# A change to a kernel

A Trainium2 kernel in raw Bass. Each change is traced through the code before it is run; then its result is given, and at the end why.

## The inputs

From the reference program:

~~~python
D_MODEL = 1024
BATCH = 1
SEQ = 512
DEPTH = 2
GRID_W = 64
CTX_LEN = 256
HEAD_DIM = 64
NA_HEADS = 4
NA_WIN_R = 8
NA_WIN_C = 16
NA_QCB = 16
NA_BAND = 32
FNET_GROUPS = 4
FNET_GROUP_DIM = 64
SWA_HEADS = 4
SWA_KV_HEADS = 2
SWA_WINDOW = 128
SWA_BLOCK = 128
HGRN_HEADS = 4
HGRN_DK = 64
HGRN_DV = 64
HGRN_CHUNK = 64
ROPE_THETA = 10000.0
EPS = 1e-6
W_A = NA_HEADS * HEAD_DIM
W_B = FNET_GROUPS * FNET_GROUP_DIM
W_C = SWA_HEADS * HEAD_DIM
W_C_KV = SWA_KV_HEADS * HEAD_DIM
W_DK = HGRN_HEADS * HGRN_DK
W_DV = HGRN_HEADS * HGRN_DV
D_MIX = W_A + W_B + W_C + W_DV
IN_SPLITS = (W_A, W_A, W_A, W_B, W_C, W_C_KV, W_C_KV, W_DK, W_DK, W_DK, W_DV, W_DV)
D_IN = sum(IN_SPLITS)
D_FF = -(-8 * D_MODEL // (3 * 256)) * 256
kernel_name = "hybrid_natten_fnet_swa_hgrn2_dit"
F32 = jnp.float32
_drawn_inputs = setup_inputs
def setup_inputs(seed: int = 0) -> dict:
    key = jax.random.key(seed)
    ks = jax.random.split(key, 20)
    nrm = lambda k, shape, s: jax.random.normal(k, shape, F32) * s
    return {
        'x': nrm(ks[0], (BATCH, SEQ, D_MODEL), 1.0),
        'c': nrm(ks[1], (BATCH, D_MODEL), 1.0),
        'ctx': nrm(ks[2], (BATCH, CTX_LEN, D_MODEL), 1.0),
        'c_ctx': nrm(ks[3], (D_MODEL,), 1.0),
        'w_ada': nrm(ks[4], (DEPTH, D_MODEL, 6 * D_MODEL), 0.5 * D_MODEL ** -0.5),
        'b_ada': nrm(ks[5], (DEPTH, 6 * D_MODEL), 0.02),
        'g_pre_mix': 1.0 + nrm(ks[6], (DEPTH, D_MODEL), 0.1),
        'g_post_mix': 1.0 + nrm(ks[7], (DEPTH, D_MODEL), 0.1),
        'g_pre_ffn': 1.0 + nrm(ks[8], (DEPTH, D_MODEL), 0.1),
        'g_post_ffn': 1.0 + nrm(ks[9], (DEPTH, D_MODEL), 0.1),
        'w_in': nrm(ks[10], (DEPTH, D_MODEL, D_IN), D_MODEL ** -0.5),
        'w_out': nrm(ks[11], (DEPTH, D_MIX, D_MODEL), D_MIX ** -0.5),
        'na_rpb': nrm(ks[12], (DEPTH, NA_HEADS, 2 * NA_WIN_R - 1, 2 * NA_WIN_C - 1), 0.2),
        'w_fnet': nrm(ks[13], (DEPTH, W_B, W_B), W_B ** -0.5),
        'swa_sink': nrm(ks[14], (DEPTH, SWA_HEADS), 1.0),
        'hgrn_lb_logits': nrm(ks[15], (2, DEPTH, W_DK), 1.0),
        'hgrn_norm_g': 1.0 + nrm(ks[16], (DEPTH, W_DV), 0.1),
        'w_ffn_in': nrm(ks[17], (DEPTH, D_MODEL, 2 * D_FF), D_MODEL ** -0.5),
        'w_ffn_out': nrm(ks[18], (DEPTH, D_FF, D_MODEL), D_FF ** -0.5),
    }
def setup_inputs(seed=0):
    import zlib
    import numpy as np
    out = dict(_drawn_inputs(seed))
    spreads = {}
    factors = {'na_rpb': 8.0, 'swa_sink': 8.0, 'hgrn_lb_logits': 3.341}
    for name, (base, spread) in spreads.items():
        noise = np.random.default_rng([zlib.crc32(name.encode()), seed]).standard_normal(out[name].shape)
        drawn = base * np.exp(spread * noise) if base else spread * noise
        out[name] = __import__('jax').numpy.asarray(drawn.astype(out[name].dtype))
    for name, factor in factors.items():
        out[name] = (out[name] * factor).astype(out[name].dtype)
    return out
~~~

## The kernel

This version passes the check below. Parts that the changes do not touch are left out, as marked.

~~~python
from contextlib import ExitStack
import numpy as np
import concourse.bass as bass
from concourse import mybir
from concourse.alu_op_type import AluOpType as ALU
ACT = mybir.ActivationFunctionType
AX_X = mybir.AxisListType.X
F32 = mybir.dt.float32
F32R = mybir.dt.float32r
U8 = mybir.dt.uint8
P = 128
D = 1024
NC = D // P
LAT, CTX = 512, 256
TOK = LAT + CTX
DEPTH = 2
DFF = 2816
GRID_W, ROWS = 64, LAT // 64
# ... lines 19 to 23 left out
N_PROJ, N_PROJ_CTX = 22, 12
# ... lines 25 to 28 left out
FFN_CHUNKS = (8, 8, 6)
RING = 3
N_OUT = NC
SH1, SC1, GT1, SH2, SC2, GT2 = (NC * i for i in range(6))
N_ADA = 6 * NC
ADA_FIRST = (SC1 + NC) // 2
G_PRE_MIX, G_POST_MIX, G_PRE_FFN, G_POST_FFN = range(4)
RPB_W = 64
RPB_PAD = 16
BAND = 32
BAND0 = (0, 8, 24, 32)
LEVELS = 7
ROOT_TABLES = "natural_log_exp_and_others"
# ... lines 42 to 47 stand in the diff
    g += N_PROJ // 2
    at["wout"] = g
    g += N_OUT // 2
    for p, kc in enumerate(FFN_CHUNKS):
# ... lines 52 to 57 left out
N_PAIRS = tile_counts(DEPTH - 1)["end"]
# ... lines 59 to 80 left out
def pieces(T):
    return ((0, HALF, 0), (HALF, TOK, 512)) if T == TOK else ((0, LAT, 0),)
def product_of(bank, T):
    return bank[:].rearrange("p (b t) -> p b t", b=2)[:, :, 0:HALF] if T == TOK else bank[:, 0:LAT]
def as_product(row, T):
    return row.rearrange("p (b t) -> p b t", b=2) if T == TOK else row
def attention_plan(kind, layer):
    return [(True, t) for t in range(4)] + ([(False, t) for t in range(2)] if layer < DEPTH - 1 else [])
def hybrid_kernel(nc, xT, cvec, wstream, adaT, badaT, gT, rpb, wf, sink, lbT, hgT, dftL, dftC, dftD, rotm,
                  rope, swamask, namask, lvmask, sqc, out):
    with ExitStack() as ctx:
        def sem(name):
            return ctx.enter_context(nc.semaphore(name))
# ... lines 94 to 98 left out
        def at(name, shape, dt, base, off=0):
            return nc.alloc_sbuf_tensor_at(name, shape, dt, offset=base + off)
        CH = TOK * 4
# ... lines 102 to 106 left out
        h_hi = at("h_hi", [P, NC, TOK], F32R, r_h)
        h_lo = at("h_lo", [P, NC, TOK], F32R, r_h, NC * CH)
        u_t = at("u_t", [P, N_PROJ, TOK], F32, r_big)
        u_at = r_big
        hid_hi = at("hid_hi", [P, 8, TOK], F32R, r_big)
        hid_lo = at("hid_lo", [P, 8, TOK], F32R, r_big, 8 * CH)
        sq = at("sq", [P, 2, TOK], F32, r_big, 16 * CH)
        tmp = at("tmp", [P, 2, TOK], F32, r_big, 18 * CH)
        lnms = at("lnms", [P, TOK], F32, r_big, 20 * CH)
        rstd = at("rstd", [P, TOK], F32, r_big, 21 * CH)
        f_t = at("f_t", [P, NC, TOK], F32, r_f)
# ... lines 118 to 130 left out
        ones, ident, blockones = consts[:, 0], consts[:, 1], consts[:, 2]
# ... lines 132 to 135 left out
        col_sh = small("col_sh", [P, NC, 2])
        col_sc = small("col_sc", [P, NC, 2])
        col_gs = small("col_gs", [P, NC, 2])
        col_gg = small("col_gg", [P, NC, 2])
        eps_c = small("eps_c", [P, 1])
# ... lines 141 to 148 left out
        nb = small("nb", [P, 3, 2])
# ... lines 150 to 189 left out
        psum = ctx.enter_context(nc.psum_tensor("psum", [P, 4096], F32))
        ps = [psum[:, 1024 * i:1024 * i + 1024] for i in range(4)]
# ... lines 192 to 195 left out
        w_hi_done, w_lo_done = sem("w_hi_done"), sem("w_lo_done")
        blk_done = sem("block_product_done")
        bank_free = [sem(f"block_bank_free{u}") for u in range(2)]
        hid_hi_done, hid_lo_done = sem("hid_hi_done"), sem("hid_lo_done")
        ada_ld = [sem(f"ada_loaded{u}") for u in range(2)]
        ada_done, ada_copied = sem("ada_products_done"), sem("ada_copied")
# ... lines 202 to 204 left out
        s_out = sem("output_stored")
        consts_done = sem("small_consts_done")
        dve_chain, act_chain, pool_chain = sem("dve_chain"), sem("act_chain"), sem("pool_chain")
        sq_sum = sem("squares_summed")
        ada_0_ld = [sem(f"ada_first_loaded{k}") for k in range(ADA_FIRST)]
        ada_0_done = sem("ada_first_done")
        sq_ready, sq_used = sem("squares_ready"), sem("squares_used")
        rstd_ready = sem("rstd_ready")
# ... lines 213 to 218 stand in the diff
        at_ld, rope_ld = sem("swa_masks_loaded"), sem("rope_tables_loaded")
        na_ld = [sem(f"na_bias_loaded{u}") for u in range(2)]
        na_mask = sem("na_mask_loaded")
        na_bias, na_st = sem("na_bias_ready"), sem("na_block_staged")
        at_pre, at_pre_c = sem("attention_v_transposed"), sem("attention_v_copied")
# ... lines 224 to 242 left out
        TP = [tile_counts(l) for l in range(DEPTH)]
        full = [l < DEPTH - 1 for l in range(DEPTH)]
        width = [TOK if f else LAT for f in full]
        MIXERS = 3
        MIX_ORDER = (6, 7, 0, 1, 4, 5, 2, 3)
# ... lines 248 to 283 left out
        LEVEL_AT = [0, 0] + [TOK - (TOK >> i) for i in range(1, LEVELS)]
        def tile_source(k):
            for l in range(DEPTH):
                b = k - 2 * TP[l]["proj"]
# ... lines 288 to 293 stand in the diff
        @block.sync
        def _(sp):
            for v in range(2):
                sp.dma_start(c_b[:, v], bass.AP(cvec.tensor, v * D, [[0, P], [1, D]])).then_inc(s_cin, 16)
# ... lines 298 to 308 left out
            def bias_table(l, cb):
                if cb >= 2:
                    sp.wait_ge(na_bias, 4 * l + cb - 1)
                for rq in range(ROWS):
                    off = (l * 15 + 7 - rq) * 4 * RPB_W + BAND0[cb] - 16 * cb + RPB_PAD
                    src = bass.AP(rpb.tensor, off, [[1, 16], [RPB_W, 4 * ROWS], [1, BAND]])
                    dst = na_r[16 * rq:16 * rq + 16, cb % 2].rearrange("p (n c) -> p n c", c=BAND)
# ... lines 316 to 325 left out
            first = RING
            for l in range(DEPTH):
# ... lines 328 to 331 left out
                sp.wait_ge(blk_done, first_out)
                sp.dma_start(sw_m[:], swamask).then_inc(at_ld, 16)
                for cb in range(2, 4):
                    bias_table(l, cb)
# ... lines 336 to 345 stand in the diff
                for q in range(p0, p0 + n):
                    for u in range(2):
                        pool.wait_ge(ada_done, 4 * q + (2 * u - 1))
                        pool.dma_start(ada_w[:, u], adaT[2 * ADA_ORDER[q] + (2 * ADA_FIRST + u)]).then_inc(ada_ld[u], 16)
            chain = [0]
            def link(ins):
# ... lines 352 to 366 stand in the diff
                half = xT.rearrange("(k c p) t -> k p c t", k=2, p=P)[k]
                pool.dma_start(x[:, NC // 2 * k:NC // 2 * (k + 1)], half).then_inc(x_ld[k], 16)
# ... lines 369 to 375 left out
            for l in range(DEPTH):
# ... lines 377 to 407 left out
                pool.wait_ge(mix_done, MIXERS * l + 3)
                tp, T = TP[l], width[l]
# ... lines 410 to 419 stand in the diff
            def link(ins):
                chain[0] += 1
                ins.then_inc(act_chain, 1)
                act.wait_ge(act_chain, chain[0])
            def split_hi(k):
                if k < N_TILES:
                    act.wait_ge(raw_ld[k % RING], 16 * (k // RING + 1))
# ... lines 427 to 433 stand in the diff
                    act.activation(as_product(dst[:, b0 + b, 0:T], T), product_of(ps[b % 2], T), ACT.Copy)\
                       .then_inc(bank_free[b % 2], 1)
            def project(l, b):
# ... lines 437 to 448 stand in the diff
                    for k in range(NC):
                        if k == NC // 2 and b < N_PROJ - 2:
                            split_hi(g0 + b + 2)
                        for _ in range(STEPS[l][b][k]):
                            next(steps)
                    project(l, b)
                    if b >= N_PROJ - 2:
                        split_hi(g0 + b + 2)
                    if PROJ_ORDER[b] == GD + 1:
                        act.preload_act_table_set(ROOT_TABLES)
            def recurrence(l):
# ... lines 460 to 489 left out
                for p in range(2):
                    act.wait_ge(hg_a[p], 8 * l + 8)
                    act.wait_ge(hg_m[p], 7 * l + 7)
                    for diag in range(2):
                        for g in range(2):
                            r, at0 = slice(64 * g, 64 * g + 64), 64 * (g if diag else 1 - g)
                            src = hd[p][r] if diag else ps[2 + p][r, :].rearrange("p (h t) -> p h t", h=2)
# ... lines 497 to 512 left out
                for p in range(2):
                    act.wait_ge(hg_ms[p], l + 1)
                    link(act.activation(hms[:, 0:T], ps[2 + p][:, 0:T], ACT.Ln, bias=eps_c[:, 0:1], scale=1.0 / HD))
                    link(act.activation(hkt[p][:, 1, 0:T], hms[:, 0:T], ACT.Exp, scale=-0.5))
                    act.sem_inc(hg_rs[p], 1)
                    yield
# ... lines 519 to 533 stand in the diff
                    act.activation(hid_hi[:, i, 0:T], tmp[:, 1, 0:T], ACT.Copy).then_inc(hid_hi_done, 1)
            nsq, nn = [0], [0]
            def mean_square(src, T, ready):
                for c in range(NC):
                    ready(c)
                    if nsq[0] >= 2:
                        act.wait_ge(sq_used, nsq[0] - 1)
                    act.activation(sq[:, c % 2, 0:T], src[:, c, 0:T], ACT.Square).then_inc(sq_ready, 1)
                    nsq[0] += 1
                inverse_root(T)
            def inverse_root(T):
# ... lines 545 to 554 stand in the diff
                    for lo, hi, v in STREAMS[:2 if T == TOK else 1]:
                        act.wait_ge(scaled, nn[0] + 1)
                        nn[0] += 1
                        act.activation(h_hi[:, c, lo:hi], tmp[:, c % 2, lo:hi], ACT.Identity,
                                       bias=col_sh[:, c, v:v + 1]).then_inc(hhi_ready, 1)
            def attention(l):
# ... lines 561 to 564 left out
                for s in range(U + 2):
# ... lines 566 to 572 left out
                    if s < U:
                        n = key_count(*tiles[s // 2])
                        last = KEYS + (s >= s_swa)
# ... lines 576 to 591 left out
            for l in range(DEPTH):
                tp, T = TP[l], width[l]
                if l == 0:
                    act.wait_ge(s_in, 16 * 6)
                    act.wait_ge(consts_done, 1)
# ... lines 597 to 604 stand in the diff
                    act.wait_ge(fn_a, sum(width[:l]) // P + j + 1)
                    act.activation(fn_ab[:, j], ps[j % 2][:, 0:512], ACT.Copy).then_inc(fn_abe, 1)
# ... lines 607 to 637 stand in the diff
                    pe.wait_ge(bank_free[u], g0 + 1)
                for n, k in enumerate(order):
                    ready(n)
                    for u in range(2):
# ... lines 642 to 661 stand in the diff
                        mm = passes(2 * g0 + b, k, h_hi, h_lo, block_width(l, PROJ_ORDER[b]), k == 0, k == NC - 1)
                        if k == NC - 1:
                            mm.then_inc(blk_done, 1)
                        for _ in range(STEPS[l][b][k]):
                            next(steps)
            nsq = [0]
            def mean_square(T):
                for c in range(NC):
                    pe.wait_ge(sq_ready, nsq[0] + 1)
                    for lo, hi, _ in STREAMS[:2 if T == TOK else 1]:
                        mm = pe.matmul(ps[2][:, lo:hi], ones, sq[:, c % 2, lo:hi], start=c == 0, stop=c == NC - 1)
# ... lines 673 to 686 stand in the diff
                done = sum(width[:l]) // P
# ... lines 688 to 740 left out
            def attention(l):
# ... lines 742 to 744 left out
                def scores(s):
                    kind, lat, i = tiles[s // 2]
                    L = local_keys(kind)
# ... lines 748 to 899 left out
            hh = [0]
            def chunks_split(parts):
                base = hh[0]
                hh[0] += NC * parts
                return lambda k: pe.wait_ge(hlo_ready, base + (k + 1) * parts)
            for l in range(DEPTH):
# ... lines 906 to 927 stand in the diff
            def link(ins):
                chain[0] += 1
                ins.then_inc(dve_chain, 1)
                dve.wait_ge(dve_chain, chain[0])
            def split_lo(k):
                if k < N_TILES:
                    dve.wait_ge(w_hi_done, k + 1)
                    dve.tensor_tensor(w_lo[:, k % RING].rearrange("p c n -> p (c n)"), raw[:, k % RING],
                                      w_hi[:, k % RING].rearrange("p c n -> p (c n)").bitcast(F32), ALU.subtract)\
                       .then_inc(w_lo_done, 1)
            def ada_pair(q):
                l, ql = (ADA_ORDER[q] + ADA_FIRST) // (N_ADA // 2), (ADA_ORDER[q] + ADA_FIRST) % (N_ADA // 2)
                dve.wait_ge(ada_copied, q + 1)
                for u in range(2):
                    dve.wait_ge(ada_ld[u], 16 * q + 16)
                    for v in range(2):
                        dve.wait_ge(ada_done, 4 * q + (2 * u + v + 1))
                        dve.tensor_tensor_reduce(ps[3][:], ada_w[:, u], c_b[:, v], 1.0, 0.0, ALU.mult, ALU.add,
                                                 ada_t[:, u, v:v + 1]).then_inc(ada_done, 1)
# ... lines 947 to 968 stand in the diff
                    dve.wait_ge(hid_hi_done, i + (q0 + 1))
                    dve.tensor_tensor(as_product(tmp[:, 1, 0:T], T), as_product(tmp[:, 0, 0:T], T), product_of(ps[1], T),
                                      ALU.mult).then_inc(bank_free[1], 1)
                    split_lo(k + 3)
# ... lines 973 to 980 stand in the diff
            def gain(l, which):
                return gcol[:, l, which].unsqueeze(2).to_broadcast([P, NC, 2])
            nrs, nhi, nlo, nm, nx = [0], [0], [0], [0], [0]
            def pre_norm(l, sh, sc, g, T):
# ... lines 985 to 989 left out
                st = STREAMS[:2 if T == TOK else 1]
                for c in range(NC + 1):
# ... lines 992 to 997 left out
                    if c:
                        for lo, hi, v in st:
                            nhi[0] += 1
                            nlo[0] += 1
                            dve.wait_ge(hhi_ready, nhi[0])
                            dve.scalar_tensor_tensor(h_lo[:, c - 1, lo:hi], tmp[:, (c - 1) % 2, lo:hi],
# ... lines 1004 to 1027 stand in the diff
                dve.wait_ge(na_ld[cb % 2], 16 * ROWS * (2 * l + cb // 2 + 1))
                for h in range(4):
# ... lines 1030 to 1032 left out
                    ins = dve.scalar_tensor_tensor(v, r, 1.0 / SCALE, m, ALU.mult, ALU.add)
# ... lines 1034 to 1137 left out
            def level_masks():
                dve.wait_ge(hg_ld, 16)
                for g in range(2):
                    r, t = slice(64 * g, 64 * g + 64), slice(64 * g, 64 * g + 64)
                    dve.tensor_tensor(hmask[r], hmask_f[r, 0:LEVELS - 1, t], hmask_f[r, LEVELS:2 * LEVELS - 1, t], ALU.add)\
                       .then_inc(hg_mc, 1)
                link(dve.tensor_tensor(ident64[:], ident[:, 0:64], ident[:, 64:128], ALU.add))
                dve.wait_ge(hg_mc, 2)
# ... lines 1146 to 1152 stand in the diff
                    level_masks()
                steps = recurrence(l)
                for b in range(N_ALONE, N_PROJ):
                    for k in range(NC):
                        if k == NC // 2:
                            split_lo(2 * g0 + b + 2)
                        for _ in range(STEPS[l][b][k]):
                            next(steps)
            def recurrence(l):
# ... lines 1162 to 1185 left out
                for p in range(2):
# ... lines 1187 to 1195 left out
                    for d in range(2):
                        ins = dve.tensor_tensor(hq[p][:, 1 - d, 0:T], u_t[:, QD + p, 0:T],
# ... lines 1198 to 1259 left out
            def gate_bounds():
# ... lines 1261 to 1263 left out
                for j in range(2):
                    ins = dve.tensor_tensor(lbt[:, j], lbc[:, :, j], lb[:], ALU.subtract)
# ... lines 1266 to 1283 left out
            for u in range(2):
                dve.wait_ge(w_hi_done, u + 1)
                dve.tensor_tensor(w_lo[:, u].rearrange("p c n -> p (c n)"), raw[:, u],
                                  w_hi[:, u].rearrange("p c n -> p (c n)").bitcast(F32), ALU.subtract)\
                   .then_inc(w_lo_done, 1)
            dve.wait_ge(s_in, 16 * 6)
            for k in range(2):
                dve.wait_ge(x_ld[k], 16)
# ... lines 1292 to 1301 stand in the diff
                for u in range(2):
                    dve.wait_ge(bank_free[u], tp["wout"] + 1)
                attention(l)
                for n, c in enumerate(MIX_ORDER):
# ... lines 1306 to 1308 left out
                    nlo[0] += 1
                    dve.wait_ge(hhi_ready, nhi[0])
                    dve.tensor_tensor(h_lo[:, c, 0:T], f_t[:, c, 0:T], h_hi[:, c, 0:T].bitcast(F32),
# ... lines 1312 to 1331 stand in the diff
    t[:, :w.shape[0] // P] = w.reshape(-1, P, P).transpose(1, 0, 2)
    return t.reshape(P, NC * P)
def _weight_stream(w_in, w_out, w_ffn_in, w_ffn_out):
    tiles = []
    swa = np.r_[0:64, 128:192, 64:128, 192:256] + 8 * P
    cols = [range(P * b, P * b + P) for b in (2, 3, 4, 5, 10, 11, 14, 15, 16, 17, 18, 19, 0, 1, 6, 7)]
# ... lines 1338 to 1342 left out
        for kc in FFN_CHUNKS:
# ... lines 1344 to 1359 left out
    first = d % 32 < 16
# ... lines 1361 to 1412 left out
~~~

## The check

Each version is built for the chip and then run in the instruction-level simulator with its race detector on. The run must end, and the outputs must be finite and agree with the reference within bounds. A version can fail by a data race, a semaphore race, a deadlock, NaN or inf, wrong values, a read of memory that it has not written, or a refusal by the build. The simulator fills memory that was never written with NaN and refuses most reads of bytes that still belong to an earlier tile.

## Change 1, to the kernel above

~~~diff
--- before.py
+++ after.py
@@ -42,6 +42,9 @@
 KEYS = 640
 STREAMS = ((0, LAT, 0), (LAT, TOK, 1))
 HALF = TOK // 2
+TAIL, HEAD = 3, 3
+def norm_parts(T):
+    return ((LAT, TOK, 1, 512), (0, LAT, 0, 0)) if T == TOK else ((0, T // 2, 0, 0), (T // 2, T, 0, 512))
 def tile_counts(layer):
     g = layer * 49
     at = {"proj": g}
@@ -213,6 +216,7 @@
         scaled = sem("scaled_ready")
         hhi_ready, hlo_ready = sem("h_hi_ready"), sem("h_lo_ready")
         x_upd, pn_m = sem("x_updated"), sem("post_norm_scaled")
+        tail_done, tail_free = sem("tail_first_part_done"), sem("tail_first_part_free")
         mix_done = sem("mixer_done")
         fn_ld, fn_a, fn_abe = sem("fnet_loaded"), sem("fnet_channels"), sem("fnet_channels_copied")
         fn_t, fn_te, fn_o = sem("fnet_tokens"), sem("fnet_tokens_copied"), sem("fnet_out")
@@ -288,6 +292,10 @@
                 if 0 <= b < N_PROJ:
                     return k - b + PROJ_ORDER[b]
             return k
+        def tail_bank(j):
+            return ps[(1, 0, 3)[j]]
+        def head_bank(j):
+            return ps[3] if j == HEAD - 1 else ps[j % 2]
         STEPS = [steps_after(l) for l in range(DEPTH)]
         def first_units(k):
             return ada_0[0][:, 2 * k:2 * k + 2] if k < 6 else ada_0[1][:, 2 * k - 12:2 * k - 10]
@@ -336,10 +344,11 @@
                 first = first_out + RING
             stream(first, N_TILES)
             outT = out.rearrange("(c p) t -> p c t", p=P)
-            for c in range(0, NC, 2):
-                sp.wait_ge(x_upd, 2 * DEPTH * NC - NC + c + 2)
-                sp.dma_start(outT[:, c:c + 2], x[:, c:c + 2, 0:LAT]).then_inc(s_out, 16)
-            sp.wait_ge(s_out, 16 * NC // 2)
+            for p, (lo, hi, _, _) in enumerate(norm_parts(LAT)):
+                for c in range(0, NC, 2):
+                    sp.wait_ge(x_upd, 2 * NC * (2 * DEPTH - 1) + NC * p + c + 2)
+                    sp.dma_start(outT[:, c:c + 2, lo:hi], x[:, c:c + 2, lo:hi]).then_inc(s_out, 16)
+            sp.wait_ge(s_out, 16 * NC)
         @block.gpsimd
         def _(pool):
             def ada_loads(p0, n):
@@ -352,15 +361,25 @@
                 chain[0] += 1
                 ins.then_inc(pool_chain, 1)
                 pool.wait_ge(pool_chain, chain[0])
+            def square(b, lo, hi):
+                f = f_t[:, b, lo:hi]
+                link(pool.tensor_tensor(sq[:, 1 if b == 0 else 0, lo:hi], f, f, ALU.mult))
+                if b:
+                    link(pool.tensor_tensor(sq[:, 1, lo:hi], sq[:, 1, lo:hi], sq[:, 0, lo:hi], ALU.add))
             def squares(g0, b0, n, T):
-                for b in range(b0, min(b0 + n, N_OUT - 1)):
+                for b in range(b0, min(b0 + n, N_OUT - TAIL)):
                     pool.wait_ge(bank_free[b % 2], g0 + b // 2 + 2)
-                    f = f_t[:, b, 0:T]
-                    link(pool.tensor_tensor(sq[:, 1 if b == 0 else 0, 0:T], f, f, ALU.mult))
-                    if b:
-                        link(pool.tensor_tensor(sq[:, 1, 0:T], sq[:, 1, 0:T], sq[:, 0, 0:T], ALU.add))
-                    if b == N_OUT - 2:
-                        pool.sem_inc(sq_sum, 1)
+                    square(b, 0, T)
+            def tail_squares(g0, T, nb):
+                for p, (lo, hi, _, _) in enumerate(norm_parts(T)):
+                    for j in range(TAIL - 1):
+                        b = N_OUT - TAIL + j
+                        if p == 0:
+                            pool.wait_ge(tail_free, TAIL * nb + j + 1)
+                        else:
+                            pool.wait_ge(bank_free[b % 2], g0 + b // 2 + 2)
+                        square(b, lo, hi)
+                    pool.sem_inc(sq_sum, 1)
             pool.dma_start(consts[:], sqc.rearrange("k p n -> p k n")).then_inc(s_in, 16)
             pool.wait_ge(ada_0_ld[0], 16)
             for k in range(2):
@@ -410,10 +429,13 @@
                 if l == 0:
                     ada_loads(11, 1)
                     squares(tp["wout"], 0, N_OUT, T)
+                    tail_squares(tp["wout"], T, 2 * l)
                     ada_loads(12, 28)
                 else:
                     squares(tp["wout"], 0, N_OUT, T)
+                    tail_squares(tp["wout"], T, 2 * l)
                 squares(tp["out", len(FFN_CHUNKS) - 1], 0, N_OUT, T)
+                tail_squares(tp["out", len(FFN_CHUNKS) - 1], T, 2 * l + 1)
         @block.scalar
         def _(act):
             chain = [0]
@@ -427,7 +449,7 @@
                     act.activation(w_hi[:, k % RING].rearrange("p c n -> p (c n)"), raw[:, k % RING], ACT.Copy)\
                        .then_inc(w_hi_done, 1)
             def copy_phase(g0, n, dst, b0, T):
-                for b in range(2 * n):
+                for b in range(n):
                     k = 2 * g0 + b
                     split_hi(k + 2)
                     act.wait_ge(blk_done, k + 1)
@@ -437,12 +459,13 @@
                 blk = PROJ_ORDER[b]
                 T = block_width(l, blk)
                 act.wait_ge(blk_done, 2 * TP[l]["proj"] + b + 1)
-                act.activation(as_product(u_t[:, blk, 0:T], T), product_of(ps[b % 2], T),
+                act.activation(as_product(u_t[:, blk, 0:T], T), product_of(head_bank(b) if l else ps[b % 2], T),
                                ACT.Silu if blk >= QD else ACT.Copy).then_inc(bank_free[b % 2], 1)
             def projections(l):
                 g0 = 2 * TP[l]["proj"]
                 for b in range(N_ALONE):
-                    split_hi(g0 + b + 2)
+                    if l == 0 or b + 2 >= HEAD:
+                        split_hi(g0 + b + 2)
                     project(l, b)
                 steps = recurrence(l)
                 for b in range(N_ALONE, N_PROJ):
@@ -519,15 +542,16 @@
                 for _ in range(7):
                     yield
             def splits_only(g0, n):
-                for b in range(2 * n):
+                for b in range(n):
                     split_hi(2 * g0 + b + 2)
-            def ffn_in(g0, n, T):
+            def ffn_in(g0, n, T, head):
                 for i in range(n):
                     k = 2 * (g0 + i)
-                    split_hi(k + 2)
+                    if i or not head:
+                        split_hi(k + 2)
                     act.wait_ge(blk_done, k + 1)
                     act.wait_ge(bank_free[1], i + (g0 + 1))
-                    act.activation(as_product(tmp[:, 0, 0:T], T), product_of(ps[0], T), ACT.Silu)\
+                    act.activation(as_product(tmp[:, 0, 0:T], T), product_of(head_bank(2 * i) if head else ps[0], T), ACT.Silu)\
                        .then_inc(bank_free[0], 1)
                     split_hi(k + 3)
                     act.wait_ge(bank_free[1], i + (g0 + 2))
@@ -545,10 +569,66 @@
                 act.wait_ge(sq_used, nsq[0])
                 link(act.activation(lnms[:, 0:T], ps[2][:, 0:T], ACT.Ln, bias=eps_c[:, 0:1], scale=1.0 / D))
                 act.activation(rstd[:, 0:T], lnms[:, 0:T], ACT.Exp, scale=-0.5).then_inc(rstd_ready, 1)
-            def late_mean_square(T):
-                act.activation(lnms[:, 0:T], f_t[:, NC - 1, 0:T], ACT.Square).then_inc(sq_ready, 1)
-                nsq[0] += 1
-                inverse_root(T)
+            def part_root(part):
+                lo, hi, _, at0 = part
+                act.wait_ge(sq_used, nsq[0])
+                link(act.activation(lnms[:, lo:hi], ps[2][:, at0:at0 + hi - lo], ACT.Ln, bias=eps_c[:, 0:1], scale=1.0 / D))
+                act.activation(rstd[:, lo:hi], lnms[:, lo:hi], ACT.Exp, scale=-0.5).then_inc(rstd_ready, 1)
+            def norm_by_parts(g0, T, nb, evict, pre):
+                parts = norm_parts(T)
+                end = g0 + N_OUT // 2 + 1
+                def copied(p, j):
+                    if not evict:
+                        return
+                    b = N_OUT - TAIL + j
+                    lo, hi, _, at0 = parts[p]
+                    if p == 0:
+                        act.wait_ge(tail_done, TAIL * nb + j + 1)
+                    else:
+                        act.wait_ge(blk_done, 2 * g0 + b + 1)
+                    act.activation(f_t[:, b, lo:hi], tail_bank(j)[:, at0:at0 + hi - lo], ACT.Copy)\
+                       .then_inc(bank_free[b % 2] if p else tail_free, 1)
+                def post_root(p):
+                    lo, hi, _, _ = parts[p]
+                    if p == 0:
+                        act.wait_ge(tail_free, TAIL * nb + TAIL)
+                    else:
+                        for u in range(2):
+                            act.wait_ge(bank_free[u], end)
+                    act.activation(lnms[:, lo:hi], f_t[:, NC - 1, lo:hi], ACT.Square).then_inc(sq_ready, 1)
+                    nsq[0] += 1
+                    part_root(parts[p])
+                def pre_root(p):
+                    lo, hi, _, _ = parts[p]
+                    for c in range(NC if pre else 0):
+                        act.wait_ge(x_upd, 2 * NC * nb + NC * p + c + 1)
+                        act.wait_ge(sq_used, nsq[0] - 1)
+                        act.activation(sq[:, c % 2, lo:hi], x[:, c, lo:hi], ACT.Square).then_inc(sq_ready, 1)
+                        nsq[0] += 1
+                    if pre:
+                        part_root(parts[p])
+                def normed_hi(p, c0, c1):
+                    lo, hi, v, _ = parts[p]
+                    for c in range(c0, c1 if pre else c0):
+                        act.wait_ge(scaled, nn[0] + 1)
+                        nn[0] += 1
+                        act.activation(h_hi[:, c, lo:hi], tmp[:, c % 2, lo:hi], ACT.Identity,
+                                       bias=col_sh[:, c, v:v + 1]).then_inc(hhi_ready, 1)
+                for j in range(TAIL):
+                    copied(0, j)
+                post_root(0)
+                pre_root(0)
+                copied(1, 0)
+                split_hi(2 * (g0 + N_OUT // 2))
+                normed_hi(0, 0, NC // 2)
+                copied(1, 1)
+                normed_hi(0, NC // 2, NC)
+                split_hi(2 * (g0 + N_OUT // 2) + 1)
+                copied(1, 2)
+                post_root(1)
+                split_hi(2 * (g0 + N_OUT // 2) + 2)
+                pre_root(1)
+                normed_hi(1, 0, NC)
             def pre_norm(T, ready):
                 mean_square(x, T, ready)
                 for c in range(NC):
@@ -597,8 +677,6 @@
                     pre_norm(TOK, lambda c: act.wait_ge(x_ld[2 * c // NC], 16))
                     act.wait_ge(consts_done, 2)
                     act.activation(lbt[:], lbt[:], ACT.Exp).then_inc(consts_done, 1)
-                else:
-                    pre_norm(TOK, lambda c: act.wait_ge(x_upd, 2 * l * NC - NC + c + 1))
                 projections(l)
                 attention(l)
                 for j in range(T // P):
@@ -607,31 +685,76 @@
                 for n, c in enumerate(MIX_ORDER):
                     act.wait_ge(mix_done, MIXERS * l + (2 if n < NC - 2 else 3))
                     act.activation(h_hi[:, c, 0:T], f_t[:, c, 0:T], ACT.Copy).then_inc(hhi_ready, 1)
-                copy_phase(tp["wout"], N_OUT // 2, f_t, 0, T)
-                act.wait_ge(bank_free[0], tp["wout"] + N_OUT // 2 + 1)
-                act.wait_ge(bank_free[1], tp["wout"] + N_OUT // 2 + 1)
-                late_mean_square(T)
-                pre_norm(T, lambda c: act.wait_ge(x_upd, 2 * l * NC + c + 1))
+                copy_phase(tp["wout"], N_OUT - TAIL, f_t, 0, T)
+                split_hi(2 * tp["wout"] + N_OUT - 1)
+                norm_by_parts(tp["wout"], T, 2 * l, True, True)
                 for p, kc in enumerate(FFN_CHUNKS):
-                    ffn_in(tp["in", p], kc, T)
+                    ffn_in(tp["in", p], kc, T, p == 0)
                     if p == len(FFN_CHUNKS) - 1:
                         act.preload_act_table_set(ROOT_TABLES)
                     if p == 0:
-                        copy_phase(tp["out", p], N_OUT // 2, f_t, 0, T)
+                        copy_phase(tp["out", p], N_OUT, f_t, 0, T)
                     else:
-                        splits_only(tp["out", p], N_OUT // 2)
-                act.wait_ge(bank_free[0], tp["end"] + 1)
-                act.wait_ge(bank_free[1], tp["end"] + 1)
-                late_mean_square(T)
+                        splits_only(tp["out", p], N_OUT if p < len(FFN_CHUNKS) - 1 else N_OUT - TAIL + 1)
+                norm_by_parts(tp["out", len(FFN_CHUNKS) - 1], T, 2 * l + 1, False, full[l])
         @block.tensor
         def _(pe):
             def passes(tile, k, rhs_hi, rhs_lo, T, begin, end):
-                u, slot = tile % 2, tile % RING
+                return passes_into(ps[tile % 2], tile, k, rhs_hi, rhs_lo, pieces(T), begin, end)
+            def passes_into(bank, tile, k, rhs_hi, rhs_lo, tokens, begin, end):
+                slot = tile % RING
                 for w, r, first, last in ((w_hi, rhs_hi, begin, False), (w_hi, rhs_lo, False, False),
                                           (w_lo, rhs_hi, False, end)):
-                    for lo, hi, at in pieces(T):
-                        mm = pe.matmul(ps[u][:, at:at + hi - lo], w[:, slot, k], r[:, k, lo:hi], start=first, stop=last)
+                    for lo, hi, at in tokens:
+                        mm = pe.matmul(bank[:, at:at + hi - lo], w[:, slot, k], r[:, k, lo:hi], start=first, stop=last)
                 return mm
+            def head_pieces(T, p):
+                if T == TOK:
+                    return ((0, HALF, 0), (HALF, LAT, 512)) if p else ((LAT, TOK, 512 + LAT - HALF),)
+                lo, hi, _, _ = norm_parts(T)[p]
+                return ((lo, hi, lo),)
+            def tail(g0, rhs_hi, rhs_lo, kc, T, nb, pre):
+                parts = norm_parts(T)
+                for p, (lo, hi, _, at0) in enumerate(parts):
+                    for j in range(TAIL):
+                        b = N_OUT - TAIL + j
+                        if p == 0:
+                            pe.wait_ge(w_lo_done, 2 * g0 + b + 1)
+                            if j < 2:
+                                pe.wait_ge(bank_free[b % 2], b // 2 + (g0 + 1))
+                            elif nb < 2:
+                                pe.wait_ge(ada_copied, (13, 41)[nb])
+                        else:
+                            pe.wait_ge(tail_free, TAIL * nb + j + 1)
+                        for k in range(kc):
+                            mm = passes_into(tail_bank(j), 2 * g0 + b, k, rhs_hi, rhs_lo, ((lo, hi, at0),), k == 0, k == kc - 1)
+                            if k == kc - 1:
+                                mm.then_inc(blk_done if p else tail_done, 1)
+                            if p and j == 0 and k == 2:
+                                late_mean_square(parts[0])
+                            if p and j == 1 and pre:
+                                part_mean_square(parts[0], NC * k // kc, NC * (k + 1) // kc)
+            def head(g0, T, nb):
+                parts = norm_parts(T)
+                base = hh[0]
+                hh[0] += 2 * NC
+                for j in range(HEAD):
+                    pe.wait_ge(w_lo_done, 2 * g0 + j + 1)
+                    for k in range(NC):
+                        if j == 0:
+                            pe.wait_ge(hlo_ready, base + k + 1)
+                        passes_into(head_bank(j), 2 * g0 + j, k, h_hi, h_lo, head_pieces(T, 0), k == 0, k == NC - 1)
+                        if j == 0 and k == 3:
+                            late_mean_square(parts[1])
+                part_mean_square(parts[1], 0, NC)
+                for u in range(2):
+                    pe.wait_ge(bank_free[u], g0 + 1)
+                for k in range(NC):
+                    pe.wait_ge(hlo_ready, base + NC + k + 1)
+                    for j in range(HEAD):
+                        mm = passes_into(head_bank(j), 2 * g0 + j, k, h_hi, h_lo, head_pieces(T, 1), k == 0, k == NC - 1)
+                        if k == NC - 1:
+                            mm.then_inc(blk_done, 1)
             def side_by_side(g0, rhs_hi, rhs_lo, kc, T, ready, order):
                 for u in range(2):
                     pe.wait_ge(w_lo_done, 2 * g0 + u + 1)
@@ -642,20 +765,23 @@
                         mm = passes(2 * g0 + u, k, rhs_hi, rhs_lo, T, n == 0, n == kc - 1)
                         if n == kc - 1:
                             mm.then_inc(blk_done, 1)
-            def product_phase(g0, n, rhs_hi, rhs_lo, kc, T, ready=None, order=range(NC)):
+            def product_phase(g0, n, rhs_hi, rhs_lo, kc, T, ready=None, order=range(NC), first=0):
                 if ready:
                     side_by_side(g0, rhs_hi, rhs_lo, kc, T, ready, order[:kc])
-                for b in range(2 if ready else 0, 2 * n):
+                for b in range(2 if ready else first, n):
                     pe.wait_ge(w_lo_done, 2 * g0 + b + 1)
                     pe.wait_ge(bank_free[b % 2], b // 2 + (g0 + 1))
                     for k in range(kc):
                         mm = passes(2 * g0 + b, k, rhs_hi, rhs_lo, T, k == 0, k == kc - 1)
                     mm.then_inc(blk_done, 1)
-            def projections(l, ready):
+            def projections(l):
                 g0 = TP[l]["proj"]
-                side_by_side(g0, h_hi, h_lo, NC, TOK, ready, range(NC))
+                if l:
+                    head(g0, TOK, 2 * l - 1)
+                else:
+                    side_by_side(g0, h_hi, h_lo, NC, TOK, chunks_split(2), range(NC))
                 steps = recurrence(l)
-                for b in range(2, N_PROJ):
+                for b in range(HEAD if l else 2, N_PROJ):
                     pe.wait_ge(w_lo_done, 2 * g0 + b + 1)
                     pe.wait_ge(bank_free[b % 2], b // 2 + (g0 + 1))
                     for k in range(NC):
@@ -673,14 +799,21 @@
                     mm.then_inc(sq_used, 1)
                     nsq[0] += 1
             late = [0]
-            def late_mean_square(T):
+            def late_mean_square(part):
+                lo, hi, _, at0 = part
                 late[0] += 1
                 for j, (ready, count, src) in enumerate(((sq_sum, late[0], sq[:, 1]), (sq_ready, nsq[0] + 1, lnms))):
                     pe.wait_ge(ready, count)
-                    for lo, hi, _ in STREAMS[:2 if T == TOK else 1]:
-                        mm = pe.matmul(ps[2][:, lo:hi], ones, src[:, lo:hi], start=j == 0, stop=j == 1)
+                    mm = pe.matmul(ps[2][:, at0:at0 + hi - lo], ones, src[:, lo:hi], start=j == 0, stop=j == 1)
                 mm.then_inc(sq_used, 1)
                 nsq[0] += 1
+            def part_mean_square(part, c0, c1):
+                lo, hi, _, at0 = part
+                for c in range(c0, c1):
+                    pe.wait_ge(sq_ready, nsq[0] + 1)
+                    pe.matmul(ps[2][:, at0:at0 + hi - lo], ones, sq[:, c % 2, lo:hi], start=c == 0,
+                              stop=c == NC - 1).then_inc(sq_used, 1)
+                    nsq[0] += 1
             def fourier(l):
                 T = width[l]
                 pe.wait_ge(fn_ld, 64 * (l + 1))
@@ -906,22 +1039,24 @@
                 tp, T = TP[l], width[l]
                 if l == 0:
                     pe.wait_ge(s_in, 16 * 6)
-                mean_square(TOK)
-                projections(l, chunks_split(2))
+                    mean_square(TOK)
+                projections(l)
                 for u in range(2):
                     pe.wait_ge(bank_free[u], tp["wout"] + 1)
                 attention(l)
                 fourier(l)
-                product_phase(tp["wout"], N_OUT // 2, h_hi, h_lo, NC, T, chunks_split(1), MIX_ORDER)
-                late_mean_square(T)
-                mean_square(T)
-                ready = chunks_split(2 if full[l] else 1)
+                product_phase(tp["wout"], N_OUT - TAIL, h_hi, h_lo, NC, T, chunks_split(1), MIX_ORDER)
+                tail(tp["wout"], h_hi, h_lo, NC, T, 2 * l, True)
+                head(tp["in", 0], T, 2 * l)
                 for p, kc in enumerate(FFN_CHUNKS):
                     done = l * 22 + sum(FFN_CHUNKS[:p])
-                    product_phase(tp["in", p], kc, h_hi, h_lo, NC, T, None if p else ready)
-                    product_phase(tp["out", p], N_OUT // 2, hid_hi, hid_lo, kc, T,
+                    last = p == len(FFN_CHUNKS) - 1
+                    product_phase(tp["in", p], 2 * kc, h_hi, h_lo, NC, T, first=0 if p else HEAD)
+                    product_phase(tp["out", p], N_OUT - TAIL if last else N_OUT, hid_hi, hid_lo, kc, T,
                                   lambda k: pe.wait_ge(hid_lo_done, done + k + 2))
-                late_mean_square(T)
+                tail(tp["out", len(FFN_CHUNKS) - 1], hid_hi, hid_lo, FFN_CHUNKS[-1], T, 2 * l + 1, full[l])
+                if not full[l]:
+                    late_mean_square(norm_parts(T)[1])
         @block.vector
         def _(dve):
             chain = [0]
@@ -947,22 +1082,25 @@
                 dve.wait_ge(ada_done, 4 * q + 5)
                 dst = ada_c[l][:].rearrange("p n v -> p (n v)")[:, 4 * ql:4 * ql + 4]
                 dve.tensor_copy(dst, ada_t[:].rearrange("p u v -> p (u v)")).then_inc(ada_copied, 1)
-            def lo_phase(g0, n, ada=(0, 0), add=False, T=TOK):
+            def lo_phase(g0, n, ada=(0, 0), add=False, T=TOK, tail=0):
                 for i in range(n):
                     for u in range(2):
                         k = 2 * (g0 + i) + u
+                        if 2 * i + u > 2 * n - tail:
+                            continue
                         split_lo(k + 2)
-                        if add:
+                        if add and 2 * i + u < 2 * n - tail:
                             dve.wait_ge(blk_done, k + 1)
                             dst = f_t[:, 2 * i + u, 0:T]
                             dve.tensor_tensor(as_product(dst, T), as_product(dst, T), product_of(ps[u], T), ALU.add)\
                                .then_inc(bank_free[u], 1)
                     if i < ada[1]:
                         ada_pair(i + ada[0])
-            def ffn_in(g0, q0, n, T, ada):
+            def ffn_in(g0, q0, n, T, ada, head):
                 for i in range(n):
                     k = 2 * (g0 + i)
-                    split_lo(k + 2)
+                    if i or not head:
+                        split_lo(k + 2)
                     dve.wait_ge(blk_done, k + 2)
                     dve.wait_ge(bank_free[0], i + (g0 + 2))
                     dve.wait_ge(hid_lo_done, i + (q0 + 1))
@@ -973,8 +1111,8 @@
                     dve.wait_ge(hid_hi_done, i + (q0 + 2))
                     dve.tensor_tensor(hid_lo[:, i, 0:T], tmp[:, 1, 0:T], hid_hi[:, i, 0:T].bitcast(F32),
                                       ALU.subtract).then_inc(hid_lo_done, 1)
-                    if i < ada[1]:
-                        ada_pair(i + ada[0])
+                    if head <= i < head + ada[1]:
+                        ada_pair(i - head + ada[0])
             def cols(l, chunk0, dst):
                 b = bada[:, l, chunk0:chunk0 + NC].unsqueeze(2).to_broadcast([P, NC, 2])
                 link(dve.tensor_tensor(dst[:], ada_c[l][:, chunk0:chunk0 + NC], b, ALU.add))
@@ -1004,24 +1142,85 @@
                                                      col_sh[:, c - 1, v:v + 1], h_hi[:, c - 1, lo:hi].bitcast(F32),
                                                      ALU.add, ALU.subtract).then_inc(hlo_ready, 1)
                 dve.wait_ge(hlo_ready, nlo[0])
-            def post_norm(l, gt, g, T):
-                cols(l, gt, col_gg)
-                link(dve.tensor_tensor(col_gg[:], col_gg[:], gain(l, g), ALU.mult))
-                nrs[0] += 1
-                dve.wait_ge(rstd_ready, nrs[0])
-                st = STREAMS[:2 if T == TOK else 1]
-                for c in range(NC + 1):
-                    if c < NC:
-                        for lo, hi, v in st:
+            def norm_by_parts(l, gt, g_post, sh, sc, g_pre, T, g0, nb, add, pre):
+                parts = norm_parts(T)
+                def added(p, j):
+                    if not add:
+                        return
+                    b = N_OUT - TAIL + j
+                    lo, hi, _, at0 = parts[p]
+                    if p == 0:
+                        dve.wait_ge(tail_done, TAIL * nb + j + 1)
+                    else:
+                        dve.wait_ge(blk_done, 2 * g0 + b + 1)
+                    dst = f_t[:, b, lo:hi]
+                    dve.tensor_tensor(dst, dst, tail_bank(j)[:, at0:at0 + hi - lo], ALU.add)\
+                       .then_inc(bank_free[b % 2] if p else tail_free, 1)
+                def root():
+                    nrs[0] += 1
+                    dve.wait_ge(rstd_ready, nrs[0])
+                def post(p, c0, c1):
+                    lo, hi, v, _ = parts[p]
+                    for c in range(c0, c1 + 1):
+                        if c < c1:
                             dve.scalar_tensor_tensor(f_t[:, c, lo:hi], f_t[:, c, lo:hi], col_gg[:, c, v:v + 1],
                                                      rstd[:, lo:hi], ALU.mult, ALU.mult).then_inc(pn_m, 1)
-                    if c:
-                        dve.wait_ge(pn_m, nm[0] + c * len(st))
-                        dve.tensor_tensor(x[:, c - 1, 0:T], x[:, c - 1, 0:T], f_t[:, c - 1, 0:T], ALU.add)\
-                           .then_inc(x_upd, 1)
-                nm[0] += NC * len(st)
-                nx[0] += NC
+                        if c > c0:
+                            dve.wait_ge(pn_m, nm[0] + 1)
+                            nm[0] += 1
+                            dve.tensor_tensor(x[:, c - 1, lo:hi], x[:, c - 1, lo:hi], f_t[:, c - 1, lo:hi], ALU.add)\
+                               .then_inc(x_upd, 1)
+                    nx[0] += c1 - c0
+                def normed(p, c0, c1):
+                    lo, hi, v, _ = parts[p]
+                    for c in range(c0, c1 + 1):
+                        if c >= 2:
+                            dve.wait_ge(hlo_ready, nlo[0])
+                        if c < c1:
+                            dve.scalar_tensor_tensor(tmp[:, c % 2, lo:hi], x[:, c, lo:hi], col_gs[:, c, v:v + 1],
+                                                     rstd[:, lo:hi], ALU.mult, ALU.mult).then_inc(scaled, 1)
+                        if c > c0:
+                            nhi[0] += 1
+                            nlo[0] += 1
+                            dve.wait_ge(hhi_ready, nhi[0])
+                            dve.scalar_tensor_tensor(h_lo[:, c - 1, lo:hi], tmp[:, (c - 1) % 2, lo:hi],
+                                                     col_sh[:, c - 1, v:v + 1], h_hi[:, c - 1, lo:hi].bitcast(F32),
+                                                     ALU.add, ALU.subtract).then_inc(hlo_ready, 1)
+                    dve.wait_ge(hlo_ready, nlo[0])
+                nxt = 2 * (g0 + N_OUT // 2)
+                cols(l, gt, col_gg)
+                link(dve.tensor_tensor(col_gg[:], col_gg[:], gain(l, g_post), ALU.mult))
+                if pre is not None:
+                    cols(pre, sh, col_sh)
+                    cols(pre, sc, col_sc)
+                    link(dve.scalar_tensor_tensor(col_gs[:], col_sc[:], 1.0, gain(pre, g_pre), ALU.add, ALU.mult))
+                for j in range(TAIL):
+                    added(0, j)
+                root()
+                post(0, 0, NC)
                 dve.wait_ge(x_upd, nx[0])
+                added(1, 0)
+                if pre is None:
+                    added(1, 1)
+                    added(1, 2)
+                    root()
+                    post(1, 0, NC)
+                    dve.wait_ge(x_upd, nx[0])
+                    return
+                root()
+                normed(0, 0, NC // 2)
+                split_lo(nxt)
+                added(1, 1)
+                normed(0, NC // 2, NC)
+                split_lo(nxt + 1)
+                added(1, 2)
+                root()
+                post(1, 0, 2)
+                split_lo(nxt + 2)
+                post(1, 2, NC)
+                dve.wait_ge(x_upd, nx[0])
+                root()
+                normed(1, 0, NC)
             def band_bias(l, cb):
                 if cb >= 2:
                     dve.wait_ge(at_m, 2 * (unit0["na", l] + 2 * (cb - 1)))
@@ -1146,7 +1345,8 @@
             def projections(l):
                 g0 = TP[l]["proj"]
                 for b in range(N_ALONE):
-                    split_lo(2 * g0 + b + 2)
+                    if l == 0 or b + 2 >= HEAD:
+                        split_lo(2 * g0 + b + 2)
                     if l == 0 and b < N_ALONE - 1:
                         ada_pair(b + 1)
                 if l == 0:
@@ -1292,10 +1492,8 @@
             dve.wait_ge(ada_0_done, 4 * ADA_FIRST)
             for l in range(DEPTH):
                 tp, T = TP[l], width[l]
-                if l:
-                    dve.wait_ge(ada_copied, 41)
-                pre_norm(l, SH1, SC1, G_PRE_MIX, TOK)
                 if l == 0:
+                    pre_norm(l, SH1, SC1, G_PRE_MIX, TOK)
                     ada_pair(0)
                     gate_bounds()
                 projections(l)
@@ -1312,20 +1510,24 @@
                                       ALU.subtract).then_inc(hlo_ready, 1)
                 for i in range(N_OUT // 2):
                     for u in range(2):
-                        split_lo(2 * tp["wout"] + 2 * i + u + 2)
+                        if 2 * i + u <= N_OUT - TAIL:
+                            split_lo(2 * tp["wout"] + 2 * i + u + 2)
                     if l == 0 and i < 2:
                         ada_pair(10 + i)
                 if l == 0:
                     dve.wait_ge(ada_copied, 13)
                     dve.wait_ge(x_back, 32)
-                post_norm(l, GT1, G_POST_MIX, T)
-                pre_norm(l, SH2, SC2, G_PRE_FFN, T)
+                norm_by_parts(l, GT1, G_POST_MIX, SH2, SC2, G_PRE_FFN, T, tp["wout"], 2 * l, False, l)
                 for p, kc in enumerate(FFN_CHUNKS):
-                    a = (12 + 12 * p, kc if p < 2 else 4) if l == 0 else (0, 0)
-                    ffn_in(tp["in", p], l * 22 + sum(FFN_CHUNKS[:p]), kc, T, a)
-                    a = (20 + 12 * p, N_OUT // 2) if l == 0 and p < 2 else (0, 0)
-                    lo_phase(tp["out", p], N_OUT // 2, ada=a, add=p > 0, T=T)
-                post_norm(l, GT2, G_POST_FFN, T)
+                    a = ((12, 7), (23, 8), (35, 5))[p] if l == 0 else (0, 0)
+                    ffn_in(tp["in", p], l * 22 + sum(FFN_CHUNKS[:p]), kc, T, a, p == 0)
+                    last = p == len(FFN_CHUNKS) - 1
+                    a = (19 + 12 * p, N_OUT // 2) if l == 0 and not last else (0, 0)
+                    lo_phase(tp["out", p], N_OUT // 2, ada=a, add=p > 0, T=T, tail=TAIL if last else 0)
+                if l == 0:
+                    dve.wait_ge(ada_copied, 41)
+                norm_by_parts(l, GT2, G_POST_FFN, SH1, SC1, G_PRE_MIX, T, tp["out", len(FFN_CHUNKS) - 1], 2 * l + 1, True,
+                              l + 1 if full[l] else None)
 ORDER = ((4, 5, 0, 1, 2, 3), (5, 4, 3, 2, 1, 0))
 def _tile(w):
     t = np.zeros((P, NC, P), w.dtype)
~~~

### Trace

1. Hunks in order.
- Constants: `TAIL, HEAD = 3, 3` and `norm_parts`.
- Semaphores `tail_done`, `tail_free`.
- `tail_bank` (ps[1], ps[0], ps[3]); `head_bank` (ps[0], ps[1], ps[3]).
- Output store: split by part, 8 DMAs.
- Pool: `square`, a shorter `squares`, `tail_squares`, and their calls.
- ACT: `copy_phase` counts blocks; `project` and `ffn_in` read `head_bank`; `norm_by_parts` replaces the late norm and later `pre_norm`.
- PE: `passes_into`, `head_pieces`, `tail`, `head`, `part_mean_square`; `late_mean_square` takes a part.
- DVE: `lo_phase` stops early, `ffn_in` shifts its ada pairs, `norm_by_parts` replaces `post_norm`; the layer loop is rewired.

2. PSUM layout. Each `ps[i]` is 1024 fp32, two banks. With T=768 the tail puts tokens 512..767 at columns 512..767 and tokens 0..511 at 0..511, so its parts sit in separate banks. The head puts part 0 at 640..895, then part 1 at 0..383 and 512..639. Does `start=k == 0` of the 512..639 piece destroy 640..895 in the same bank? The Trainium skill's PSUM page says a first matmul clears bits and not data; `head` finishes all part-0 groups before part 1, so nothing more accumulates there. `product_of` reads 0:384 and 512:896, matching tokens 0..383 and 384..767. With T=512 the head uses 0..255 then 256..511, again sequential groups, read as `bank[:, 0:LAT]`.

3. Are the banks free for `tail` and `head`? Block 5 waits `bank_free[1]` at g0+3 and block 6 `bank_free[0]` at g0+4. The baseline is one extra increment, so these are exactly the earlier blocks. Block 7 goes to ps[3], the ada scratch. For nb=0, `ada_copied` ≥ 13 covers pairs 10 and 11, since pair q ends at q+2. For nb=1, 41 requires pair 39: 12..18, 19..22, 23..30, 31..34, 35..39 run without a gap. For nb=2 the out projection has already waited for every mixed chunk; the mixers' own ps[3] lines are left out. At nb=3 the earlier head block 2 has long been freed.

Head part 0 with T=768 writes only second banks, freed by the `tail_free` waits inside `tail`. Part 1 waits `bank_free[u]` ≥ g0+1, which counts blocks 5, 6 and 7. With T=512 part 0 writes the first bank, where only tail part 0 was, and that too is freed.

4. Could DVE's ada scratch overwrite head block 2 in ps[3]? `if head <= i < head + ada[1]` starts at i=1, after `bank_free[0]` ≥ g0+3, counting blocks 0 and 2. ACT's block-2 read is thus complete. `head_bank(2 * i)` selects ps[3] only for i=1. PE block 3 waits `bank_free[1]` ≥ g0+2, and block 4 waits `bank_free[0]` ≥ g0+3. In layer 1 `project` frees block 2 the same way, and PE cannot pass block 4 before it.

5. Weight ring of three. ACT in wout splits tiles 2..6 in `copy_phase`, then tile 7; DVE splits up to `2 * i + u <= 5`, tile 7. The last FFN out uses six splits on both engines, also tiles 2..7. The norm then splits next tiles 0, 1, 2, which replace tiles 5, 6, 7 after their second-part `blk_done`. The following code skips exactly tile 2 (`if i or not head`, `b + 2 >= HEAD`). No index is duplicated or lost; past the last tile, `if k < N_TILES` makes the split empty.

6. Walk nb=0 for a deadlock. PE computes the three first parts. ACT copies them, raising `tail_free` to 3; Pool squares blocks 5 and 6 and raises `sq_sum` to 1. ACT squares chunk 7 into `lnms`. PE at second-part j=0, k=2 sums both; ACT makes `rstd`; DVE posts part 0, raising `x_upd` to 8. ACT's eight squares alternate with PE's j=1 sums. PE's j=2 needs nothing further from ACT. In `head`, j=0 k=3 waits for the second late square: ACT reaches it after `normed_hi(0, ...)` and `copied(1, 2)`, fed by DVE alone. Tile 2 for j=2 comes from `split_hi` after `post_root(1)` and DVE's `split_lo(nxt + 2)` after two posts. Then the eight part-1 sums run, and part-1 `hlo_ready` follows. No cycle closes.

7. With adding (nb=1), DVE frees the banks. `added(1, 1)` waits for PE j=1, whose sums need ACT `pre_root(0)`, already issued before ACT's `normed_hi`. `added(1, 2)` precedes DVE's third `root()`, and ACT's `post_root(1)` waits `end` = g0+5, four blocks plus baseline. For kc=6 the sums split 0-1, 1-2, 2-4, 4-5, 5-6, 6-8: all eight. At nb=3 no pre-norm exists, and PE calls `late_mean_square(norm_parts(T)[1])` after the tail while DVE adds all three; it ends.

8. Overlapping writes. Does normed part 0 overwrite `h_hi` still read by the wout tail? It writes tokens 512..767; tail part 1 reads 0..511. At T=512 the halves are likewise disjoint. `h_lo` follows the same split. Pool's part-1 squares use `sq` columns disjoint from ACT's part-0 squares. Before ACT reuses `sq` in a part, its `x_upd` wait descends from the late sum and hence from `sq_sum`. `lnms` and `rstd` are per part; rewriting `rstd` for the pre-norm follows all `x_upd` of the part. DVE's `c >= 2` wait keeps two `tmp` slots safe, including the resumed c=4 call.

9. Does PSUM ps[2] collide? Part sums live at the two banks separately; the next sum into a part waits for a square depending on `rstd_ready`, after the `Ln` read. Clean.

10. Counts. `x_upd` gains 16 per norm; the output waits 48+8p+c+2 and nb=3 spans 49..64. Eight stores give 128 = `16 * NC`. `hh` and `nlo` both advance 16 per head. `sq_sum` and `late` advance two per norm. Each `rstd_ready` has one `root()` in the same order.

11. Data reads. Column constants for the next pre-norm are now formed earlier; `ada_copied` ≥ 13 and ≥ 41 are waited for first, and the earlier consumers of `col_sh` are behind `blk_done`. In layer 1 the head assumes its third projection block has all 768 tokens; `PROJ_ORDER` is left out, so this stays unproved but nothing printed contradicts it.

12. Forecast: no printed line yields a failure. The riskiest access is head block 2 in ps[3] beside DVE's ada scratch, closed by `head <= i` after the `bank_free[0]` wait. Residual risk sits in the hidden projection order and hidden ring waits.

Verdict before the run: it passes the check (chance of passing: 82 in 100).

### Result

The version passed the check. It also gave the right result on a Trainium2 chip.

## Why change 1 passed

A near version deadlocked:

~~~text
DeadlockException: Deadlock detected!
simulate(): machine quiescent with 19 timeline(s) still parked — deadlock:
  core 0 I-16084: parked on SemWait { wait: SyncWait { sync_type: semaphore, id: 137, ant_name: Some("rstd_ready"), wait_mode: sem_ge_imm, wait_value: Some(15), wait_reg: None }, receive_overhead_ns: 7 }
  core 0 I-16117: parked on SemWait { wait: SyncWait { sync_type: semaphore, id: 97, ant_name: Some("barrier_Pool_Activation_PE_DVE_SP_release"), wait_mode: sem_ge_imm, wait_value: Some(1), wait_reg: None }, receive_overhead_ns: 12 }
[cut]
~~~

From that version to this one:

~~~diff
--- before.py
+++ after.py
@@ -1056,4 +1056,6 @@
                                   lambda k: pe.wait_ge(hid_lo_done, done + k + 2))
                 tail(tp["out", len(FFN_CHUNKS) - 1], hid_hi, hid_lo, FFN_CHUNKS[-1], T, 2 * l + 1, full[l])
+                if not full[l]:
+                    late_mean_square(norm_parts(T)[1])
         @block.vector
         def _(dve):
~~~

The break point is the last norm, nb=3. `late_mean_square` for part 0 sits inside `tail`; for part 1 it sits inside `head`, the next phase's first products. After nb=0, 1 and 2 a head follows: FFN-in of layer 0, projections of layer 1, FFN-in of layer 1. After nb=3 none does, so `if not full[l]: late_mean_square(norm_parts(T)[1])` must supply the sum.

Without it, ACT's `part_root` has no final `sq_used` increment to pass, so the last `rstd_ready` increment never comes. The count fits the message: the first pre-norm gives 1, nb=0, 1 and 2 give 4 each (two post, two pre), reaching 13, and nb=3 gives 2, reaching 15. DVE's second `root()` there waits for 15, and the near version parks on exactly `rstd_ready` 15. The message shows DVE's end of the chain; ACT parked on `sq_used` is likely, in the cut part. The parked barrier release is likely an engine waiting at the end.

The rule comes from the code: every `root()` needs its own sum on PE. The chip run gave the right result for this version; the near version on a chip is not run.

The trace in hindsight. Step 7 decided it: at nb=3 there is no pre-norm and PE calls `late_mean_square(norm_parts(T)[1])` after the tail. Step 10 pairs `late` with `sq_sum`, two per norm, which that call completes.

Step 6 is false in "`copied(1, 2)`, fed by DVE alone": at nb=0 it waits `act.wait_ge(blk_done, 2 * g0 + b + 1)`, an increment by PE's j=2 product. That product precedes `head`, so the order still holds.

Step 3 leaves the mixers' ps[3] lines open, step 11 rests on the unprinted `PROJ_ORDER`, and step 12 names hidden ring waits. The simulator pass settles these for the checker; the chip run shows a right result there.

To carry over. When part of a reduction is moved into the start of the following phase, check the last phase, which has no follower, and count every producer of the semaphore against its final wait.
